# A change to a kernel

A Trainium2 kernel in raw Bass. Each change is traced through the code before it is run; then its result is given, and at the end why.

## The inputs

From the reference program:

~~~python
D_MODEL = 1024
BATCH = 1
SEQ = 1024
DEPTH = 2
GRID_W = 64
CTX_LEN = 256
N_MIXERS = 2
D_INNER = D_MODEL
HEAD_DIM = 64
N_HEADS = D_INNER // HEAD_DIM
N_FGROUPS = 8
FGROUP_DIM = D_INNER // N_FGROUPS
LORA_DECAY = 64
LORA_ICLR = 64
LORA_VRES = 32
N_DIR = 2
N_TSHIFT = 6
N_FOURIER = (DEPTH + 1) // 2
N_RWKV = DEPTH // 2
RMS_EPS = 1e-6
GN_EPS = 64e-5
kernel_name = "fnet_rwkv7_sandwich_adaln_prefix_trunk"
_drawn_inputs = setup_inputs
def setup_inputs(seed: int = 0) -> dict:
    key = jax.random.key(seed)
    ks = iter(jax.random.split(key, 40))
    nrm = lambda shape, s: jax.random.normal(next(ks), shape, jnp.float32) * s
    nv = max(N_RWKV - 1, 0)
    return {
        "x": nrm((BATCH, SEQ, D_MODEL), 1.0),
        "c": nrm((BATCH, D_MODEL), 1.0),
        "ctx": nrm((BATCH, CTX_LEN, D_MODEL), 1.0),
        "c_ctx": nrm((D_MODEL,), 1.0),
        "mod_w": nrm((DEPTH, D_MODEL, 3 * D_MODEL), D_MODEL ** -0.5),
        "mod_b": nrm((DEPTH, 3 * D_MODEL), 0.02),
        "norm_pre": 1.0 + nrm((DEPTH, D_MODEL), 0.05),
        "norm_post": 1.0 + nrm((DEPTH, D_MODEL), 0.05),
        "f_w_in": nrm((N_FOURIER, D_MODEL, 2 * D_INNER), D_MODEL ** -0.5),
        "f_w_mix": nrm((N_FOURIER, N_FGROUPS, FGROUP_DIM, FGROUP_DIM), FGROUP_DIM ** -0.5),
        "f_b_mix": nrm((N_FOURIER, D_INNER), 0.02),
        "f_w_out": nrm((N_FOURIER, D_INNER, D_MODEL), D_INNER ** -0.5),
        "r_mu": jax.random.uniform(next(ks), (N_RWKV, N_TSHIFT, D_MODEL), jnp.float32),
        "r_w_in": nrm((N_RWKV, 4, D_MODEL, D_INNER), D_MODEL ** -0.5),
        "r_w0": jax.random.uniform(next(ks), (N_RWKV, N_DIR, D_INNER), jnp.float32, minval=-3.0, maxval=0.5),
        "r_w1": nrm((N_RWKV, N_DIR, D_MODEL, LORA_DECAY), D_MODEL ** -0.5),
        "r_w2": nrm((N_RWKV, N_DIR, LORA_DECAY, D_INNER), 0.5 * LORA_DECAY ** -0.5),
        "r_a0": nrm((N_RWKV, N_DIR, D_INNER), 0.5),
        "r_a1": nrm((N_RWKV, N_DIR, D_MODEL, LORA_ICLR), D_MODEL ** -0.5),
        "r_a2": nrm((N_RWKV, N_DIR, LORA_ICLR, D_INNER), LORA_ICLR ** -0.5),
        "r_v0": nrm((nv, D_INNER), 0.5),
        "r_v1": nrm((nv, D_MODEL, LORA_VRES), D_MODEL ** -0.5),
        "r_v2": nrm((nv, LORA_VRES, D_INNER), LORA_VRES ** -0.5),
        "r_k_k": 1.0 + nrm((N_RWKV, D_INNER), 0.1),
        "r_k_a": 1.0 + nrm((N_RWKV, D_INNER), 0.1),
        "r_r_k": nrm((N_RWKV, N_HEADS, HEAD_DIM), 0.1),
        "r_ln_w": 1.0 + nrm((N_RWKV, D_INNER), 0.05),
        "r_ln_b": nrm((N_RWKV, D_INNER), 0.01),
        "r_w_out": nrm((N_RWKV, D_INNER, D_MODEL), D_INNER ** -0.5),
    }
def setup_inputs(seed=0):
    import zlib
    import numpy as np
    out = dict(_drawn_inputs(seed))
    spreads = {}
    factors = {'f_b_mix': 3.676, 'r_ln_w': 2.852, 'r_ln_b': 40.768}
    for name, (base, spread) in spreads.items():
        noise = np.random.default_rng([zlib.crc32(name.encode()), seed]).standard_normal(out[name].shape)
        drawn = base * np.exp(spread * noise) if base else spread * noise
        out[name] = __import__('jax').numpy.asarray(drawn.astype(out[name].dtype))
    for name, factor in factors.items():
        out[name] = (out[name] * factor).astype(out[name].dtype)
    return out
~~~

## The kernel

This version passes the check below. Parts that the changes do not touch are left out, as marked.

~~~python
from contextlib import ExitStack
import numpy as np
import concourse.bass as bass
from concourse import mybir
F32 = mybir.dt.float32
I32 = mybir.dt.int32
AX = mybir.AxisListType.X
ALU = mybir.AluOpType
ACT = mybir.ActivationFunctionType
P = 128
D = 1024
KT = D // P
# ... lines 13 to 15 left out
HD = 64
LORA = 64
NDIR = 2
CH = 128
NCH = T // CH
# ... lines 21 to 35 left out
def lat(a):
    return slice(CTX + a, CTX + LAT)
def build(nc, A):
    es = ExitStack()
    with es:
# ... lines 41 to 88 left out
        def mod_pre(v, l, c, done):
            v.scalar_tensor_tensor(pre_s[:, l, :, c], mod[:, l, KT:2 * KT, c], 1.0, vcol("norm_pre", l * KT, KT), ALU.add, ALU.mult).then_inc(done, 1)
        def mod_post(v, l, c, done):
            v.tensor_tensor(post_s[:, l, :, c], mod[:, l, 2 * KT:3 * KT, c], vcol("norm_post", l * KT, KT), ALU.mult).then_inc(done, 1)
        def post_diag(v, layer, c, diag, done):
            v.tensor_tensor(diag, ident[:].unsqueeze(1).broadcast_to([P, KT, P]),
                            post_s[:, layer, :, c].unsqueeze(2).broadcast_to([P, KT, P]), ALU.mult).then_inc(done, 1)
# ... lines 96 to 108 left out
        with ExitStack() as ph:
# ... lines 110 to 160 left out
            AFFINE = ((1, slice(0, CTX)), (0, slice(CTX, CTX + HALF)), (0, slice(CTX + HALF, T)))
            with nc.Block() as block:
# ... lines 163 to 281 left out
                def _(v):
                    v.memset(ps[:, 0, :], 0.0).then_inc(cleared, 1)
                    v.wait_ge(vec_in, 16)
                    v.tensor_scalar(kam[:], vcol("k_a", 0, KT), -1.0, 1.0, ALU.mult, ALU.add).then_inc(scaled, 1)
                    v.tensor_scalar(nkk[:], vcol("k_k", 0, KT), -1.0, None, ALU.mult).then_inc(scaled, 1)
                    v.wait_ge(cond_sig, 1)
                    v.tensor_tensor(cond[:].rearrange("p k c -> p c k"), vec[:, 0:2 * KT].rearrange("p (c k) -> p c k", c=2),
                                    sig[:].rearrange("p (c k) -> p c k", c=2), ALU.mult).then_inc(cond_ready, 1)
# ... lines 290 to 293 left out
                    for k in range(KT):
                        v.wait_ge(x_in[k], 16)
                        v.tensor_tensor(h0[:, k, :], xt[:, k, :], rstd[:], ALU.mult).then_inc(xn_ready, 1)
# ... lines 297 to 311 left out
                    for c, r in AFFINE:
                        for k in range(1, KT, 2):
                            v.tensor_scalar(h0[:, k, r], h0[:, k, r], pre_s[:, 0, k, c:c + 1], mod[:, 0, k, c:c + 1], ALU.mult, ALU.add).then_inc(h_dve, 1)
# ... lines 315 to 328 left out
                    def gated(g, i, a, n, z):
                        v.wait_ge(zs_out, g * 3 + i)
                        v.tensor_tensor(zb[:, 0, a:a + n], zsig[:, a:a + n], z, ALU.mult).then_inc(z_out, 1)
                    for g in range(KT):
# ... lines 333 to 378 left out
                        v.scalar_tensor_tensor(fgo[:, g, :], fb[:], vcol("f_b_mix", g), zb[:, 0, :], ALU.add, ALU.mult).then_inc(fg_out, 1)
# ... lines 380 to 498 left out
        with ExitStack() as ph:
# ... lines 500 to 517 left out
            cols = lambda t: slice(t * P, t * P + P)
            def shift_ctx(v, done, i):
# ... lines 520 to 529 left out
                v.scalar_tensor_tensor(fgo[:, :, a:b], nbc[:, :, a:b], 0.5, h[:, :, a:b], ALU.mult, ALU.subtract).then_inc(done, 1)
# ... lines 531 to 533 left out
            with nc.Block() as block:
# ... lines 535 to 668 left out
                def _(v):
                    def scaled(n):
# ... lines 671 to 675 left out
                        v.scalar_tensor_tensor(t1[n % 2][:], oband(n), rs[:, 0, n:n + 1], postb[:, cnd(ORDER[n])], ALU.mult, ALU.mult).then_inc(o_used, 1)
                    def diag(n):
# ... lines 678 to 682 left out
                        v.scalar_tensor_tensor(dg[n % 4][:], ident[:], rs[:, 1, n:n + 1], ident[:], ALU.mult, ALU.mult).then_inc(dg_ready, 1)
# ... lines 684 to 688 left out
                    def shift_right(t):
# ... lines 690 to 694 left out
                        v.scalar_tensor_tensor(fgo[:, :, cols(t)], n[:], 0.25, h, ALU.mult, ALU.subtract).then_inc(sh_done, 1)
# ... lines 696 to 699 left out
                    for n in range(NT):
# ... lines 701 to 722 left out
                        if n in (7, 8):
                            v.wait_ge(sh_done, 6)
                            for k in range(4 * (n - 7), 4 * (n - 7) + 4):
                                v.scalar_tensor_tensor(wmid[:, k, :], fgo[:, k, 512:1024], vcol("mu", 4 * KT + k), h1[:, k, 512:1024],
                                                       ALU.mult, ALU.add).then_inc(wmixed, 1)
# ... lines 728 to 734 left out
        with ExitStack() as ph:
# ... lines 736 to 743 left out
            sa = [unit(3 + 2 * u, 2).rearrange("p (d t) -> p d t", d=NDIR) for u in range(2)]
            ksum = fo[:, 2, 1, 0:LAT]
            sw, vo = [fo[:, 0], fo[:, 1]], sa
# ... lines 747 to 789 left out
            half = lambda h: slice(h * HD, (h + 1) * HD)
# ... lines 791 to 793 left out
            with nc.Block() as block:
# ... lines 795 to 906 left out
                def _(pe):
# ... lines 908 to 913 left out
                    def up(e, b):
# ... lines 915 to 923 left out
                        for d in range(NDIR):
                            r = slice(d * LORA, (d + 1) * LORA)
# ... lines 926 to 1028 left out
                def _(act):
                    def up_sigmoid(e, b):
# ... lines 1031 to 1041 left out
                        for d in range(NDIR):
                            act.activation((sw, sa)[m][j % 2][:, d, a:a + n], ps[:, 6 + d, 0:n], ACT.Sigmoid,
# ... lines 1044 to 1058 left out
                    def factor(j):
# ... lines 1060 to 1062 left out
                        for d in range(NDIR):
                            act.activation(fo[:, 0, d], sa[j % 2][:, d], ACT.Identity, scale=vcol("k_a", j), bias=kam[:, j:j + 1]).then_inc(am_ready, 1)
# ... lines 1065 to 1139 left out
                def _(g):
                    for j in range(KT):
                        g.wait_ge(k_out, j * 6 + 6)
                        g.wait_ge(am_ready, j * 2 + 2)
                        for d in range(NDIR):
                            g.tensor_tensor(fo[:, 0, d], kn[j % 2], fo[:, 0, d], ALU.mult).then_inc(kd_steps, 1)
# ... lines 1146 to 1165 left out
                def _(v):
                    def mix_in(mu_i, blks, after=None, need=None, out=xt):
                        for b, (a, n) in enumerate(blks):
# ... lines 1169 to 1171 left out
                            for k in range(KT):
                                v.scalar_tensor_tensor(out[:, k, o:o + n], dl[:, k, a:a + n], vcol("mu", mu_i * KT + k), h1[:, k, a:a + n],
                                                       ALU.mult, ALU.add).then_inc(mixed, 1)
                    def k_tile(j):
# ... lines 1176 to 1191 left out
                        for p_, i, o in banks:
                            count(v.scalar_tensor_tensor(o, i, nkk[:, j:j + 1], p_, ALU.mult, ALU.mult))
                        v.wait_ge(up_out, j * 6 + 6)
                        v.wait_ge(kk_steps, j * KK + 6)
                        for d in range(NDIR):
                            count(v.scalar_tensor_tensor(fo[:, 1, d], fo[:, 2, 0], -1.0, sa[j % 2][:, d], ALU.mult, ALU.mult))
# ... lines 1198 to 1204 left out
                    def rk_tile(i):
# ... lines 1206 to 1212 left out
                        v.scalar_tensor_tensor(four_c(rk), four_c(ro[q % 2][m]), vcol("r_k", RTILE(i)), ks[i % 2], ALU.mult, ALU.mult).then_inc(rkc, 1)
                    def bonus_out(i):
# ... lines 1215 to 1217 left out
                        v.tensor_tensor(four_c(bv), ps[:, 3:5, :].rearrange("p b (k t) -> p (b k) t", k=2), vn[i % 2], ALU.mult).then_inc(b_out, 1)
# ... lines 1219 to 1233 left out
                    def gate(q, o):
# ... lines 1235 to 1237 left out
                        v.tensor_tensor(c, gs[i], ps[:, BX[q % 2], :] if o == "21" else c, ALU.mult).then_inc(g_out, 1)
                    def mix_gate(lo, b, i):
                        v.wait_ge(p_mm, part_done(NPAIR - 1, i))
                        cols = slice(CTX + 512 * b, CTX + 512 * b + 512)
                        for k in range(lo, lo + 4):
                            v.scalar_tensor_tensor(xt[:, k, cols], dl[:, k, cols], vcol("mu", 3 * KT + k), h1[:, k, cols], ALU.mult, ALU.add).then_inc(mixed, 1)
# ... lines 1244 to 1319 left out
        NL, NH = LAT // P, KT * 2
# ... lines 1321 to 1326 left out
        every = lambda a: a.unsqueeze(2).broadcast_to([P, NH, HD])
        def load_tile(sp, n, y_in, b_in, g_in):
            tok = slice(ORDER[n] * P, ORDER[n] * P + P)
# ... lines 1330 to 1336 left out
        def centre(v, n):
            return v.scalar_tensor_tensor(heads(y[n % 2][:]), every(sm[n % 2][:]), -1.0 / HD, heads(y[n % 2][:]), ALU.mult, ALU.add)
# ... lines 1339 to 1346 left out
        def by_deviation(v, n):
            return v.tensor_tensor(heads(y[n % 2][:]), heads(y[n % 2][:]), every(sv[n % 2][:]), ALU.mult)
# ... lines 1349 to 1351 left out
        with ExitStack() as ph:
# ... lines 1353 to 1356 left out
            x1 = sb("x1", [P, NL, D])
# ... lines 1358 to 1367 left out
            with nc.Block() as block:
                @block.sync
                def _(sp):
                    sp.dma_start(x1[:], x1_d.rearrange("n p d -> p n d")).then_inc(x_in, 16)
# ... lines 1372 to 1376 left out
                    for n, t in enumerate(ORDER):
                        sp.wait_ge(res, n + 1)
                        sp.dma_start(A["out"][t], x1[:, t]).then_inc(st, 16)
# ... lines 1380 to 1446 left out
                def _(g):
                    post_diag(g, 1, 0, pd[:], pd_ready)
                    for n, t in enumerate(ORDER):
# ... lines 1450 to 1452 left out
                        g.tensor_tensor(x1[:, t], t1[n % 2][:], x1[:, t], ALU.add).then_inc(res, 1)
                @block.vector
                def _(v):
# ... lines 1456 to 1471 left out
                    def gate(n):
                        r = n % 2
                        for i in two:
                            half = slice(i * 4, i * 4 + 4)
# ... lines 1476 to 1478 left out
                            v.tensor_tensor(gl[r][:, half], gl[r][:, half], bi[r][:, half], ALU.add).then_inc(biased, 1)
                            v.wait_ge(biased, n * 2 + i + 1)
                            if n >= 2:
                                v.wait_ge(g_in[r], n // 2 * 16)
                            v.tensor_tensor(gl[r][:, half], gl[r][:, half], gi[r][:, half], ALU.mult).then_inc(gated, 1)
                    def out(n):
                        v.wait_ge(o_root, n + 1)
                        v.reciprocal(rs[:, n:n + 1], rs[:, n:n + 1]).then_inc(o_inv, 1)
                        v.wait_ge(o_inv, n + 1)
                        if n == 0:
                            v.wait_ge(pb_out, 2)
                        v.scalar_tensor_tensor(t1[n % 2][:], oband(n), rs[:, n:n + 1], pb[:], ALU.mult, ALU.mult).then_inc(o_used, 1)
                    means(1)
                    gate(0)
                    norm(1)
                    for n in range(NL + 1):
                        if n:
                            out(n - 1)
                        if n + 1 < NL:
                            gate(n + 1)
                        if n + 2 < NL:
                            means(n + 2)
                            norm(n + 2)
CK = 64
LEVELS = (2, 4, 8, 16, 32)
NMASK = 256 + 128 * len(LEVELS)
SETS = 5
REG = {"r": 0, "st": 128, "sa": 256}
PA = {"g0": 1, "g1": 2, "t2": 3, "m2": 4, "t4": 5}
PB = {"m4": 1, "t8": 2, "m8": 3, "t16": 4, "m16": 5, "t32": 6, "mt32": 7}
AA = {"n0": 1, "n1": 2, "m2": 3}
AB = {"m4": 1, "m8": 2, "m16": 3, "xt": 4}
DA = {"x0": 1, "x1": 2, "mt1": 3, "m1": 4, "t2": 5, "mt2": 6, "t4": 7}
DB = {"mt4": 1, "t8": 2, "mt8": 3, "t16": 4, "mt16": 5, "t32": 6}
LAT_ONLY = lambda n: [0, 0] + [n] * (NCH - 2)
PER = {"first": [len(PA)] * NCH, "second": [len(PB)] * NCH, "act_first": [len(AA)] * NCH, "act_second": [len(AB)] * NCH,
       "dve_first": [len(DA)] * NCH, "dve_second": [len(DB)] * NCH, "two": [2] * NCH,
       "operands": [4, 4] + [5] * (NCH - 2), "rmask": LAT_ONLY(2), "y": LAT_ONLY(2),
       "state": [2] * (NCH - 1) + [1]}
def count(per, j, cc, i):
    n = PER[per]
    full, rest = divmod(cc, NCH)
    return j * sum(n) + (full * sum(n) + sum(n[:rest]) + i)
def mirror(cc):
    c = cc % NCH
    return cc - c + (1 - c if c < 2 else NCH + 1 - c)
def scan(nc, es, sem, ps, A, fe_d, v_d, y_d, w_last, first, ones, gate_st):
    load_tile, both_ways, head_sums, centre, squares, square_sums, deviation, inverse, by_deviation = first
    ph = es.enter_context(ExitStack())
    def sb(name, shape, dt=F32):
        return ph.enter_context(nc.sbuf_tensor(name, shape, dt))
    two = range(2)
    B4 = 2 * NDIR
    own = lambda h: slice(h * HD, (h + 1) * HD)
    other = lambda h: own(1 - h)
    tab = sb("scan_tab", [P, 576])
    ident, restart = tab[:, 0:64], tab[:, 448:576]
    xmask = [tab[:, 64 + d * 192:256 + d * 192] for d in range(NDIR)]
    maskf = sb("mask_in", [P, NMASK])
    mask = sb("mask", [P, NMASK], I32)
    F = [sb(f"feat{s}", [P, 1792]) for s in two]
    cum = [sb(f"cum{s}", [P, B4, CK]) for s in two]
    E1 = [sb(f"decay{l}", [P, 272]) for l in range(SETS)]
    E3 = [sb(f"growth{s}", [P, B4, CK]) for s in two]
    bk = [sb(f"bk{s}", [P, B4, 2, CK]) for s in two]
    ar, NG, XG = ([sb(f"{n}{l}", [P, B4, 3, CK]) for l in range(SETS)] for n in ("ar", "NG", "XG"))
# ... lines 1545 to 1563 left out
    cum_ready, exp_ready, op_ready, sp_ready = sem("cum_ready"), sem("exp_ready"), sem("operands_ready"), sem("sp_ready")
    pa, pb, pr, psa, pst, py = (sem(n) for n in ("pe_first", "pe_second", "pe_r", "pe_sa", "pe_state", "pe_y"))
# ... lines 1566 to 1568 left out
    is_lat = lambda cc: cc % NCH >= 2
    par = lambda cc: cc % 2
    lng = lambda cc: cc % SETS
    trd = lambda j, cc: (j * NCH + cc) % 3
    flat = lambda t: t.rearrange("p b t -> p (b t)")
    d4 = lambda a: a.rearrange("p (d b) t -> p d b t", d=2)
# ... lines 1575 to 1577 left out
    def chunk_done(eng, j, cc):
        if is_lat(cc):
# ... lines 1580 to 1602 left out
    def decays(cc, rows, lo, ds):
        return E1[lng(cc)][rows, lo:lo + 2 * ds].rearrange("p (d x) -> p d x", d=2)
    def before(cc, rows):
        return decays(cc, rows, 0, 134)[:, :, 0:132].rearrange("p d (b y) -> p d b y", y=66)[:, :, :, 0:CK]
    def upto(cc, rows):
        return decays(cc, rows, 1, 132)[:, :, 0:132].rearrange("p d (b y) -> p d b y", y=66)[:, :, :, 0:CK]
    def pend(cc, rows):
        return decays(cc, rows, 64, 69)[:, :, 0:67:66]
    def pend_turn(c, rows, sub):
        lo, step = (64, 135) if sub == 0 else (130, 3)
        return E1[lng(c)][rows, lo:lo + step + 1:step]
    with nc.Block() as block:
        @block.sync
        def _(sp):
            sp.dma_start(tab[:], A["stab"]).then_inc(tab_in, 16)
            def load_f(j, cc):
                s = par(cc)
                ge(sp, op_ready, count("operands", j, cc - 1, 0))
                sp.dma_start(F[s][:, 0:512], fe_d[j * NCH + cc, :, 0:4].rearrange("p f t -> p (f t)")).then_inc(ld_f[s], 16)
                sp.dma_start(F[s][:, 640:1152], fe_d[j * NCH + mirror(cc), :, 3:7].rearrange("p f t -> p (f t)")).then_inc(ld_f[s], 16)
                if is_lat(cc):
                    sp.dma_start(F[s][:, 512:640], fe_d[j * NCH + cc, :, 7]).then_inc(ld_f[s], 16)
                    sp.dma_start(F[s][:, 1152:1280], fe_d[j * NCH + mirror(cc), :, 7]).then_inc(ld_f[s], 16)
            def load_v(j, cc):
                l = lng(cc)
# ... lines 1628 to 1632 left out
            def store_y(j, c):
                s = par(c)
# ... lines 1635 to 1639 left out
            def period(j, c, ahead):
                if c + 4 >= 0 and (ahead or c + 4 < NCH):
# ... lines 1642 to 1644 left out
                if c + 3 >= 0 and (ahead or c + 3 < NCH):
                    load_v(j, c + 3)
                if c >= 0 and is_lat(c):
# ... lines 1648 to 1650 left out
            for j in range(KT):
                for c in range(0 if j else -4, NCH):
                    period(j, c, j < KT - 1)
                    if j == KT - 1 and c == NCH - 3:
                        sp.wait_ge(y_st[0], KT * 256 - 64)
                        sp.wait_ge(y_st[1], KT * 256 - 128)
                        for u in two:
                            sp.wait_ge(gate_st[u], KT // 4 * 64)
                        load_tile(sp, 0, y0_in, y0_in, y0_in)
                        load_tile(sp, 1, y1_in, y1_in, y1_in)
            sp.wait_ge(wl_in, KT * 16)
            sp.wait_ge(y1_in, 48)
            for s in two:
                sp.wait_ge(y_st[s], KT * 4 * 64)
        @block.gpsimd
        def _(g):
            for l in range(SETS):
                g.memset(E1[l][:], 1.0).then_inc(decay_ones, 1)
            g.wait_ge(tab_in, 16)
            def state_scaled(j, c, sub):
                l = lng(c)
                g.wait_ge(dst, count("two", j, c, sub) + 1)
                g.tensor_tensor(SP[:], S[sub][:], pend_turn(c, slice(0, P), sub).unsqueeze(2).broadcast_to([P, NDIR, CK]), ALU.mult).then_inc(sp_ready, 1)
            def operands(j, cc):
                s, l = par(cc), lng(cc)
                every = slice(0, P)
                fe = lambda rows, lo, x: F[s][rows, lo:lo + 2 * x].rearrange("p (d x) -> p d x", d=2)[:, :, 0:P].rearrange("p d (b t) -> p d b t", b=2)
                g.wait_ge(exp_ready, count("two", j, cc, 2))
                ge(g, pa, count("first", j, cc - 2, PA["g1"]))
# ... lines 1680 to 1697 stand in the diff
        @block.scalar
        def _(act):
            act.activation(warm[:], ones[:, 0:1], ACT.Exp)
            act.wait_ge(decay_ones, SETS)
            act.wait_ge(tab_in, 16)
            def identities(s):
                for e in [MT1[s]] + [TT[k][s] for k in LEVELS]:
                    act.activation(e[:], ident.unsqueeze(1).broadcast_to([P, B4, CK]), ACT.Copy).then_inc(msk, 1)
            identities(0)
            def exps(j, cc):
                s, l = par(cc), lng(cc)
                act.wait_ge(cum_ready, count("two", j, cc, 2))
                chunk_done(act, j, cc - SETS)
                act.activation(E1[l][:, 0:264].rearrange("p (b y) -> p b y", y=66)[:, :, 1:CK + 1], cum[s][:], ACT.Exp, scale=-DECAY).then_inc(exp_ready, 1)
                ge(act, op_ready, count("operands", j, cc - 2, 2))
                act.activation(E3[s][:], cum[s][:], ACT.Exp, scale=DECAY).then_inc(exp_ready, 1)
            def first_n(j, cc, d):
                act.wait_ge(pa, count("first", j, cc, PA[f"g{d}"]))
                act.activation(gout(NG[lng(cc)], d, 0, 2), gall(0, 0, 2), ACT.Copy).then_inc(aa, 1)
            def first_m2(j, cc):
                act.wait_ge(pa, count("first", j, cc, PA["m2"]))
                act.activation(changed(M_cols[par(cc)], 2), changed(ps[:, 4, :], 2), ACT.Copy).then_inc(aa, 1)
            def second(j, cc, name):
                act.wait_ge(pb, count("second", j, cc, PB["mt32" if name == "xt" else name]))
                if name == "xt":
                    act.activation(x_cols(MT[trd(j, cc)]), x_cols(lev(5)), ACT.Copy).then_inc(ab, 1)
                else:
                    k = int(name[1:])
                    act.activation(changed(M_cols[par(cc)], k), changed(ps[:, 5, :], k), ACT.Copy).then_inc(ab, 1)
            def r(j, c, sub):
                act.wait_ge(pr, count("two", j, c, sub + 1))
                act.activation(Rs[sub][:], chain(sub, "r"), ACT.Copy).then_inc(ard, 1)
            def sa(j, c, sub):
                act.wait_ge(psa, count("two", j, c, sub + 1))
                act.activation(SA[sub][:], chain(sub, "sa"), ACT.Copy).then_inc(asa, 1)
            def y(j, c, sub):
                if sub == 0:
                    ge(act, y_st[par(c)], j * 256 + (c - 2) // 2 * 64)
                act.wait_ge(py, count("y", j, c, sub + 1))
# ... lines 1737 to 1766 stand in the diff
                    y(j, c, 1)
                if B_:
                    second(j, c + 1, "xt")
            for j in range(KT):
                for c in range(0 if j else -3, NCH):
                    period(j, c, j < KT - 1)
            act.wait_ge(y0_centred, 1)
            squares(act, 0).then_inc(y0_sq, 1)
            act.wait_ge(y0_sq_sum, 1)
            deviation(act, 0).then_inc(y0_root, 1)
        @block.vector
        def _(v):
            v.wait_ge(tab_in, 16)
            v.memset(S[0][:], 0.0).then_inc(dst, 1)
            def masks():
                v.wait_ge(mask_in, 16)
                v.tensor_copy(mask[:], maskf[:]).then_inc(mask_ready, 1)
                v.wait_ge(mask_ready, 1)
                v.wait_ge(msk, 2 * 6)
            def masked(k, cc, bank):
                lo = 256 + LEVELS.index(k) * 128
                return v.copy_predicated(changed(TT_cols[k][par(cc)], k), runs(mask[:, lo:lo + 128], k), changed(ps[:, bank, :], k))
            def cums(j, cc):
                s = par(cc)
                v.wait_ge(ld_f[s], j * 288 + (cc // NCH * 288 + 32 + cc % NCH // 2 * 64))
                ge(v, exp_ready, count("two", j, cc - 2, 2))
                v.tensor_tensor_scan(flat(cum[s][:, 0:2]), restart, F[s][:, 256:384], 0.0, ALU.mult, ALU.add).then_inc(cum_ready, 1)
                v.tensor_tensor_scan(flat(cum[s][:, 2:4])[:, ::-1], restart, F[s][:, 1024:1152][:, ::-1], 0.0, ALU.mult, ALU.add).then_inc(cum_ready, 1)
            def first_mt1(j, cc):
                s = par(cc)
                v.wait_ge(aa, count("act_first", j, cc, AA["n1"]))
                v.copy_predicated(MT1[s][:], mask[:, 0:256].rearrange("p (b t) -> p b t", b=B4), NG[lng(cc)][:, :, 0, :]).then_inc(da, 1)
            def first_m1(j, cc):
                s = par(cc)
                v.wait_ge(da, count("dve_first", j, cc, DA["mt1"]))
                v.transpose(flat(M[s]), flat(MT1[s][:])).then_inc(da, 1)
            def first_x(j, cc, d):
                n = 3 if is_lat(cc) else 2
                v.wait_ge(pa, count("first", j, cc, PA[f"g{d}"]))
                v.tensor_tensor(gout(XG[lng(cc)], d, 0, n), gall(1, 0, n), xmask[d][:, 0:n * CK].unsqueeze(1).broadcast_to([P, 2, n * CK]), ALU.mult).then_inc(da, 1)
            def first_r(j, cc, d):
                v.wait_ge(aa, count("act_first", j, cc, AA[f"n{d}"]))
                v.tensor_tensor(gout(NG[lng(cc)], d, 2, 3), gall(0, 2, 3), xmask[d][:, 128:192].unsqueeze(1).broadcast_to([P, 2, CK]), ALU.mult).then_inc(drm, 1)
            def first_t(j, cc, k):
                v.wait_ge(pa, count("first", j, cc, PA[f"t{k}"]))
                masked(k, cc, 4).then_inc(da, 1)
            def first_mt2(j, cc):
                v.wait_ge(aa, count("act_first", j, cc, AA["m2"]))
                v.transpose(flat(MT[trd(j, cc)][:]), flat(M[par(cc)])).then_inc(da, 1)
            def second_t(j, cc, k):
                v.wait_ge(pb, count("second", j, cc, PB[f"t{k}"]))
                masked(k, cc, 5).then_inc(db, 1)
            def second_mt(j, cc, k):
                v.wait_ge(ab, count("act_second", j, cc, AB[f"m{k}"]))
                v.transpose(flat(MT[trd(j, cc)][:]), flat(M[par(cc)])).then_inc(db, 1)
            def state(j, c, sub):
                if c == NCH - 1 and sub == 1:
                    v.wait_ge(psa, count("two", j, c, 2))
                    v.memset(S[0][:], 0.0).then_inc(dst, 1)
                    return
                v.wait_ge(sp_ready, count("state", j, c, sub + 1))
                v.wait_ge(pst, count("state", j, c, sub + 1))
                v.tensor_tensor(S[1 - sub][:], chain(sub, "st"), SP[:], ALU.add).then_inc(dst, 1)
            def period(j, c, ahead):
                A_, B_, Q_ = c + 2 >= 0 and (ahead or c + 2 < NCH), c + 1 >= 0 and (ahead or c + 1 < NCH), c >= 0
                if ahead or c + 3 < NCH:
# ... lines 1833 to 1869 stand in the diff
                    period(j, c, j < KT - 1)
            v.wait_ge(y0_in, 48)
            both_ways(v, 0).then_inc(y0_sum, 1)
            v.wait_ge(y0_sum, 1)
            head_sums(v, 0).then_inc(y0_means, 1)
            v.wait_ge(y0_means, 1)
            centre(v, 0).then_inc(y0_centred, 1)
            v.wait_ge(y0_sq, 1)
            square_sums(v, 0).then_inc(y0_sq_sum, 1)
            v.wait_ge(y0_root, 1)
            inverse(v, 0).then_inc(y0_inv, 1)
            v.wait_ge(y0_inv, 1)
            by_deviation(v, 0).then_inc(y0_normed, 1)
            v.wait_ge(y0_normed, 1)
        @block.tensor
        def _(pe):
            pairs = [(d, h) for d in range(NDIR) for h in two]
            def products(j, cc, d):
                s, l = par(cc), lng(cc)
                n = 3 if is_lat(cc) else 2
                if d == 0:
                    pe.wait_ge(op_ready, count("operands", j, cc + 1, 0))
                    ge(pe, aa, count("act_first", j, cc - 1, AA["n1"]))
                    ge(pe, da, count("dve_first", j, cc - 1, DA["x1"]))
                    ge(pe, drm, count("rmask", j, cc, 0))
                else:
                    pe.wait_ge(aa, count("act_first", j, cc, AA["n0"]))
                    pe.wait_ge(da, count("dve_first", j, cc, DA["x0"]))
                    ge(pe, drm, count("rmask", j, cc, 1 if is_lat(cc) else 0))
                for b in two:
                    i = 2 * d + b
                    for h in two:
                        o = own(h)
                        pe.matmul(gp(o, 0, b, n), bk[s][o, i, h, :], ar[l][o, i, 0:n, :], start=True, stop=True)
                    for h in two:
                        o = own(h)
                        mm = pe.matmul(gp(other(h), 1, b, n), bk[s][o, i, 1 - h, :], ar[l][o, i, 0:n, :], start=True, stop=True)
                mm.then_inc(pa, 1)
# ... lines 1908 to 1913 left out
            def t2(j, cc):
                s = par(cc)
                pe.wait_ge(da, count("dve_first", j, cc, DA["m1"]))
                ge(pe, da, count("dve_first", j, cc - 1, DA["t4"]))
                level(lev(4), NG[lng(cc)][:, :, 0, :], M[s], pa)
            def m2(j, cc):
                s = par(cc)
                pe.wait_ge(da, count("dve_first", j, cc, DA["t2"]))
                level(lev(4), MT1[s], TT[2][s], pa)
            def t4(j, cc):
                s = par(cc)
                pe.wait_ge(aa, count("act_first", j, cc, AA["m2"]))
                level(lev(4), NG[lng(cc)][:, :, 0, :], M[s], pa)
            def m4(j, cc):
                s = par(cc)
                pe.wait_ge(da, count("dve_first", j, cc, DA["t4"]))
                ge(pe, ab, count("act_second", j, cc - 1, AB["xt"]))
                level(lev(5), MT[trd(j, cc)], TT[4][s], pb)
            def t(j, cc, k):
                s = par(cc)
                pe.wait_ge(ab, count("act_second", j, cc, AB[f"m{k // 2}"]))
                level(lev(5), NG[lng(cc)][:, :, 0, :], M[s], pb)
            def m(j, cc, k):
                s = par(cc)
                pe.wait_ge(db, count("dve_second", j, cc, DB[f"t{k}"]))
                level(lev(5), MT[trd(j, cc)], TT[k][s], pb)
            def mt32(j, cc):
                s = par(cc)
# ... lines 1942 to 1949 left out
            def v_of_a(j, nx, d):
                c, sub = nx
                i = at(sub, d)
                for h in two:
                    pe.matmul(chain(sub, "r")[own(h), d, :], XG[lng(c)][other(h), i, 0, :], V[lng(c)][other(h), i, :], start=d == 0, stop=False, skip_group_check=True)
            def v_of_k(j, nx, d):
                c, sub = nx
                i = at(sub, d)
                for h in two:
                    mm = pe.matmul(chain(sub, "st")[own(h), d, :], XG[lng(c)][other(h), i, 1, :], V[lng(c)][other(h), i, :], start=False, stop=False, skip_group_check=True)
                return mm
            def v_of_r(j, nx, d):
                c, sub = nx
                i = at(sub, d)
                for h in two:
                    pe.matmul(ybank(sub)[own(h), d, :], XG[lng(c)][other(h), i, 2, :], V[lng(c)][other(h), i, :], start=d == 0, stop=False, skip_group_check=True)
            def v_ready(j, cc):
                pe.wait_ge(ld_v[lng(cc)], j * 128 + (cc // NCH * 128 + 64 + cc % NCH // SETS * 64))
                pe.wait_ge(da, count("dve_first", j, cc, DA["x1"]))
# ... lines 1969 to 1977 left out
            def a_state(j, c, sub):
# ... lines 1979 to 1984 left out
                for d in range(NDIR):
                    for h in two:
                        o = own(h)
                        mm = pe.matmul(chain(sub, "r")[o, d, :], ar[lng(c)][o, at(sub, d), 0, :], S[sub][o, d, :], start=False, stop=True, skip_group_check=True)
# ... lines 1989 to 1991 left out
            def r_state(j, c, sub):
                nx = following(j, c, sub)
                for d in range(NDIR):
                    if is_lat(c):
                        for h in two:
                            o = own(h)
                            pe.matmul(ybank(sub)[o, d, :], ar[lng(c)][o, at(sub, d), 2, :], S[sub][o, d, :], start=False, stop=False, skip_group_check=True)
                    if nx and has_state(nx):
                        v_of_k(j, nx, d)
            def sa(j, c, sub):
                nx = following(j, c, sub)
                pe.wait_ge(ard, count("two", j, c, sub + 1))
                if sub == 0:
                    pe.wait_ge(ab, count("act_second", j, c, AB["xt"]))
                ride = nx and is_lat(nx[0])
                if ride:
                    last = nx[0] - 1
                    ge(pe, ay, count("y", j, last, nx[1] + 1 if is_lat(last) else 0))
                for d in range(NDIR):
                    for h in two:
                        o = own(h)
                        mm = pe.matmul(chain(sub, "sa")[o, d, :], MT[trd(j, c)][o, at(sub, d), :], Rs[sub][o, d, :], start=False, stop=True, skip_group_check=True)
                    if ride:
                        v_of_r(j, nx, d)
                mm.then_inc(psa, 1)
            def b_state(j, c, sub):
                pe.wait_ge(asa, count("two", j, c, sub + 1))
                if not has_state((c, sub)):
                    return
                for d, h in pairs:
                    o = own(h)
                    mm = pe.matmul(chain(sub, "st")[o, d, :], NG[lng(c)][o, at(sub, d), 1, :], SA[sub][o, d, :], start=False, stop=True, skip_group_check=True)
                mm.then_inc(pst, 1)
            def y(j, c, sub):
                if sub == 0:
                    pe.wait_ge(drm, count("rmask", j, c, 2))
                for d, h in pairs:
                    o = own(h)
                    mm = pe.matmul(ybank(sub)[o, d, :], NG[lng(c)][o, at(sub, d), 2, :], SA[sub][o, d, :], start=False, stop=True, skip_group_check=True)
                mm.then_inc(py, 1)
            def period(j, c, ahead):
                A_, B_, Q_ = c + 2 >= 0 and (ahead or c + 2 < NCH), c + 1 >= 0 and (ahead or c + 1 < NCH), c >= 0
                a, b = c + 2, c + 1
# ... lines 2035 to 2057 stand in the diff
                if B_:
                    t(j, b, 16)
                if Q_:
                    sa(j, c, 1)
                if A_:
                    t2(j, a)
                if B_:
# ... lines 2065 to 2076 stand in the diff
                    mt32(j, b)
                if j == 0 and c == -1:
                    v_alone(j, (0, 0))
            pe.wait_ge(tab_in, 16)
            for j in range(KT):
                for c in range(0 if j else -2, NCH):
                    period(j, c, j < KT - 1)
    ph.close()
def kernel(x, c, ctx, c_ctx, mod_w, mod_b, norm_pre, norm_post, f_w_in, f_w_mix, f_b_mix, f_w_out,
           r_mu, r_w_in, r_w0, r_w1, r_w2, r_a0, r_a1, r_a2, r_v0, r_v1, r_v2,
           r_k_k, r_k_a, r_r_k, r_ln_w, r_ln_b, r_w_out):
    import concourse.bacc as bacc
    from concourse.bass_utils import run_bass_kernel_spmd
    n = lambda a: np.asarray(a)
    cols = lambda a: n(a).reshape(-1, P).T
    slabs = lambda w, e: np.ascontiguousarray(n(w).reshape(KT, P, e, P).transpose(2, 1, 0, 3))
    rows_of = lambda w: np.ascontiguousarray(w.reshape(KT, P, D).transpose(1, 0, 2))
    vec = np.ascontiguousarray(np.concatenate([cols(a) for a in (
        c, c_ctx, n(mod_b)[0], n(mod_b)[1], norm_pre, norm_post, f_b_mix, r_mu, r_w0, r_a0, r_k_k, r_k_a, r_r_k, r_ln_w, r_ln_b)], axis=1))
    ang = lambda a, b, m: 2 * np.pi * ((np.outer(np.arange(a), np.arange(b)) % m) / m)
    cg = ang(P, P, P)
    ctab = np.stack([np.cos(cg), np.sin(cg)], axis=1) / np.sqrt(P)
    QUART = HALF // 2
    tg = ang(QUART, HALF + 1, LAT)
    ct, st = np.cos(tg) / np.sqrt(LAT), np.sin(tg) / np.sqrt(LAT)
    st[0] = np.sin(np.pi * np.arange(HALF + 1) / 2) / np.sqrt(LAT)
    both = lambda a, b: np.stack([a, b], axis=1).reshape(2, P, 2, -1).transpose(1, 0, 2, 3)
    teven, todd = both(ct[:, 0::2], np.sin(tg[:, 0::2]) / np.sqrt(LAT)), both(ct[:, 1::2], st[:, 1::2])
    xg = ang(P, CTX, CTX)
    tctx = np.stack([np.cos(xg), -np.sin(xg)], axis=1) / np.sqrt(CTX)
# ... lines 2107 to 2143 left out
~~~

## The check

Each version is built for the chip and then run in the instruction-level simulator with its race detector on. The run must end, and the outputs must be finite and agree with the reference within bounds. A version can fail by a data race, a semaphore race, a deadlock, NaN or inf, wrong values, a read of memory that it has not written, or a refusal by the build. The simulator fills memory that was never written with NaN and refuses most reads of bytes that still belong to an earlier tile.

## Change 1, to the kernel above

~~~diff
--- before.py
+++ after.py
@@ -1680,18 +1680,24 @@
                 for slot, lo in ((0, 128), (1, 0)):
                     g.tensor_tensor(d4(bk[s][:, :, slot, :]), fe(every, lo, 768), d4(E3[s][:]), ALU.mult).then_inc(op_ready, 1)
                 chunk_done(g, j, cc - SETS)
-                g.tensor_tensor(d4(ar[l][:, :, 0, :]), fe(every, 384, 256), before(cc, every), ALU.mult).then_inc(op_ready, 1)
+                if is_lat(cc):
+                    g.tensor_tensor(d4(ar[l][:, :, 2, :]), fe(every, 512, 640), upto(cc, every), ALU.mult).then_inc(op_ready, 1)
                 g.tensor_tensor(d4(ar[l][:, :, 1, :]), d4(ident.unsqueeze(1).broadcast_to([P, B4, CK])),
                                 pend(cc, every).unsqueeze(3).broadcast_to([P, 2, 2, CK]), ALU.mult).then_inc(op_ready, 1)
-                if is_lat(cc):
-                    g.tensor_tensor(d4(ar[l][:, :, 2, :]), fe(every, 512, 640), upto(cc, every), ALU.mult).then_inc(op_ready, 1)
+            def last_operand(j, cc):
+                s, l = par(cc), lng(cc)
+                every = slice(0, P)
+                g.tensor_tensor(d4(ar[l][:, :, 0, :]), F[s][:, 384:896].rearrange("p (d x) -> p d x", d=2)[:, :, 0:P].rearrange("p d (b t) -> p d b t", b=2), before(cc, every), ALU.mult).then_inc(op_ready, 1)
             def period(j, c, ahead):
+                coming = ahead or c + 3 < NCH
                 if c >= 0:
                     state_scaled(j, c, 0)
-                    if c < NCH - 1:
-                        state_scaled(j, c, 1)
-                if ahead or c + 3 < NCH:
+                if coming:
                     operands(j, c + 3)
+                if 0 <= c < NCH - 1:
+                    state_scaled(j, c, 1)
+                if coming:
+                    last_operand(j, c + 3)
             for j in range(KT):
                 for c in range(0 if j else -3, NCH):
                     period(j, c, j < KT - 1)
@@ -1737,30 +1743,29 @@
                 act.activation(turn(sub, Y[par(c)]), ybank(sub), ACT.Copy).then_inc(ay, 1)
             def period(j, c, ahead):
                 A_, B_, Q_ = c + 2 >= 0 and (ahead or c + 2 < NCH), c + 1 >= 0 and (ahead or c + 1 < NCH), c >= 0
+                if Q_:
+                    r(j, c, 0)
+                if A_:
+                    first_n(j, c + 2, 0)
                 if B_:
                     second(j, c + 1, "m4")
                 if Q_:
-                    r(j, c, 0)
+                    sa(j, c, 0)
                 if ahead or c + 3 < NCH:
                     exps(j, c + 3)
                 if j == 0 and c == -2:
                     identities(1)
                 if A_:
-                    first_n(j, c + 2, 0)
-                if Q_:
-                    sa(j, c, 0)
+                    first_n(j, c + 2, 1)
                 if B_:
                     second(j, c + 1, "m8")
-                if A_:
-                    first_n(j, c + 2, 1)
                 if Q_ and is_lat(c):
                     y(j, c, 0)
                 if Q_:
                     r(j, c, 1)
+                    sa(j, c, 1)
                 if B_:
                     second(j, c + 1, "m16")
-                if Q_:
-                    sa(j, c, 1)
                 if A_:
                     first_m2(j, c + 2)
                 if Q_ and is_lat(c):
@@ -1833,37 +1838,34 @@
                     cums(j, c + 3)
                 if j == 0 and c == -2:
                     masks()
+                if A_:
+                    first_x(j, c + 2, 0)
+                if A_ and is_lat(c + 2):
+                    first_r(j, c + 2, 0)
                 if B_:
                     second_mt(j, c + 1, 4)
-                if A_:
-                    first_x(j, c + 2, 0)
-                    if is_lat(c + 2):
-                        first_r(j, c + 2, 0)
-                if B_:
                     second_t(j, c + 1, 8)
                 if Q_:
                     state(j, c, 0)
-                if B_:
-                    second_mt(j, c + 1, 8)
                 if A_:
-                    first_x(j, c + 2, 1)
                     first_mt1(j, c + 2)
                     first_m1(j, c + 2)
                 if B_:
+                    second_mt(j, c + 1, 8)
                     second_t(j, c + 1, 16)
                 if A_:
-                    if is_lat(c + 2):
-                        first_r(j, c + 2, 1)
                     first_t(j, c + 2, 2)
+                    first_x(j, c + 2, 1)
+                if B_:
+                    second_mt(j, c + 1, 16)
+                if A_ and is_lat(c + 2):
+                    first_r(j, c + 2, 1)
                 if Q_:
                     state(j, c, 1)
                 if B_:
-                    second_mt(j, c + 1, 16)
+                    second_t(j, c + 1, 32)
                 if A_:
                     first_mt2(j, c + 2)
-                if B_:
-                    second_t(j, c + 1, 32)
-                if A_:
                     first_t(j, c + 2, 4)
             for j in range(KT):
                 for c in range(0 if j else -3, NCH):
@@ -2035,23 +2037,23 @@
                 lat = Q_ and is_lat(c)
                 if Q_:
                     a_state(j, c, 0)
-                    r_state(j, c, 0)
+                if A_:
+                    products(j, a, 0)
                 if B_:
                     m4(j, b)
-                if A_:
-                    products(j, a, 0)
                 if Q_:
+                    r_state(j, c, 0)
                     sa(j, c, 0)
                 if B_:
                     t(j, b, 8)
+                if A_:
+                    products(j, a, 1)
                 if Q_:
                     b_state(j, c, 0)
+                if B_:
+                    m(j, b, 8)
                 if lat:
                     y(j, c, 0)
-                if B_:
-                    m(j, b, 8)
-                if A_:
-                    products(j, a, 1)
                 if Q_:
                     a_state(j, c, 1)
                     r_state(j, c, 1)
@@ -2065,12 +2067,12 @@
                     m(j, b, 16)
                 if Q_:
                     b_state(j, c, 1)
-                if lat:
-                    y(j, c, 1)
                 if A_:
                     m2(j, a)
                 if B_:
                     t(j, b, 32)
+                if lat:
+                    y(j, c, 1)
                 if A_:
                     t4(j, a)
                 if B_:
~~~

### Trace

1. The hunks, in order.
- Pool: `operands` now issues the bk pair, then `ar` slot 2 (lat only), then slot 1. Slot 0 moves to `last_operand`. `state_scaled(j, c, 1)` now falls between the two. Touches `ar`, `F`, `E1`, `SP`, `op_ready`, `sp_ready`.
- ACT: `r(j,c,0)` and `first_n(·,0)` move ahead of `second m4`; `first_n(·,1)` goes before `m8`; `sa(·,1)` goes before `m16`. Touches `aa`, `ab`, `ard`, `asa`.
- DVE: `first_x(·,0)` and `first_r(·,0)` move ahead of `second_mt 4`. `first_mt1` and `first_m1` move up, and `first_x(·,1)` moves down past `first_t(·,2)`. Touches `da`, `db`, `drm`, `XG`, `MT1`, `M`.
- PE: `products` 0 before `m4`, `r_state` after it; `products` 1 before `b_state`; `m 8` before `y 0`; `y 1` after `t 32`. Touches `pa`, `pb`, `psa`, `py` and the banks.

2. Pool, new operand. `F[s][:, 384:896]` is written out where `fe(every, 384, 256)` gave `384:384 + 2*256`, so the bytes are the same, with the same `d`/`b`/`t` split. `last_operand` defines its own `s, l, every`. The instruction is an SBUF-only `tensor_tensor` on Pool, and the Trainium skill bars that engine from PSUM. Legal.

3. Pool, counts. Is `op_ready` still 4 per context chunk and 5 per lat chunk? Two bk, one or no slot 2, slot 1, slot 0: 4 or 5, which matches `"operands": [4, 4] + [5] * (NCH - 2)`. `exps` waits for `count("operands", j, cc - 2, 2)`, which still names the two bk reads of `E3`. `load_f` and `products` wait on whole chunks (`cc - 1, 0` and `cc + 1, 0`), so the last operand is included wherever it stands. The `sp_ready` order stays sub 0, then sub 1. The slot order is closed by these whole-chunk waits.

4. ACT, counts. `aa` per chunk: `first_n` 0, `first_n` 1, `first_m2`, giving 1, 2, 3 as in `AA`. `ab`: m4, m8, m16, xt, as in `AB`. These tables still hold.

5. PE, counts. `pa`: products 0, products 1, t2, m2, t4, which is `PA`. `pb` keeps m4, t8, m8, t16, m16, t32, mt32 from the printed order. These hold too.

6. DVE, counts. `db`: mt4, t8, mt8, t16, mt16, t32, as in `DB`. Now `da`, whose incrementing lines are `first_x`, `first_mt1`, `first_m1`, `first_t` and `first_mt2`, seven per chunk. The table is `DA = {"x0": 1, "x1": 2, "mt1": 3, "m1": 4, "t2": 5, "mt2": 6, "t4": 7}`, and no hunk touches it. The old DVE order was x0, x1, mt1, m1, t2, mt2, t4, which fits. The new order is x0, mt1, m1, t2, x1, mt2, t4, so values 2 to 5 now mean different instructions. Do the waits by name still get what they ask for, or can one never be met?

7. The waits on these names:
- `first_m1`: `v.wait_ge(da, count("dve_first", j, cc, DA["mt1"]))`, base + 3, on DVE itself.
- PE `t2`: `DA["m1"]`, base + 4.
- PE `m2`: `DA["t2"]`, base + 5.
- `v_ready` and the next chunk's `products` 0: `DA["x1"]`, base + 2.

In `first_m1`, the increments that DVE has issued before the wait are x0 (1) and mt1 (2). The next `da` increment on that queue is `first_m1`'s own transpose, behind the wait. Another engine incrementing `da` would be needed to reach 3. The table has seven entries, `PER` gives `len(DA)` per chunk, and the seven DVE lines already supply them all; no printed line elsewhere increments `da`.

8. First trips, to see whether that wait is actually reached. Take j = 0.
- c = -3: SP has issued its load of `F` for cc = 0 at c = -4; DVE runs `cums(0, 0)`, `cum_ready` 2; ACT runs `exps(0, 0)`, `exp_ready` 2; Pool runs `operands(0, 0)` and `last_operand(0, 0)`. cc = 0 is a context chunk, so `op_ready` reaches 4.
- c = -2: `A_` is true with cc = 0, `B_` and `Q_` false. PE `products(0, 0, 0)` waits for `op_ready` 4, runs, `pa` = 1.
- ACT now does `first_n(0, 0, 0)` first: `pa` ≥ 1 is met, `aa` = 1. Then `exps(0, 1)` needs `cum_ready` 4, supplied by DVE's `cums(0, 1)` at the head of its period. Then `identities(1)` brings `msk` to 12.
- DVE: `masks()` waits for `msk` 12. ACT reaches it without needing any later DVE step, since `first_n(·,0)` needs only PE. Passed.
- DVE `first_x(0, 0, 0)`: `pa` ≥ 1, done, `da` = 1. Chunk 0 is not lat, so no `first_r`.
- PE `products(0, 0, 1)`: `aa` ≥ 1 and `da` ≥ 1 are met, `pa` = 2.
- ACT `first_n(0, 0, 1)`: `pa` ≥ 2 met, `aa` = 2.
- DVE `first_mt1(0, 0)`: `aa` ≥ 2 met, `da` = 2.
- DVE `first_m1(0, 0)`: needs `da` ≥ 3. `da` is 2. `first_x(0, 0, 1)`, which would once have made the second, now stands after it on the same queue.

DVE stops here for good.

9. Can anything else move past it? PE's next instruction is `t2(0, 0)`, which wants `da` ≥ 4: stuck. ACT's next in this period is `first_m2`, which wants `pa` at `PA["m2"]`, that is 4, after t2: stuck. Pool can finish chunk 1, then waits for `exp_ready` of chunk 2, which ACT does not reach. SP then waits on `op_ready`. All five queues halt.

10. Could a race be met sooner? Before the stop, only chunk 0's products, one mask multiply, two copies, `mt1` and chunk 1's early operands have run. `first_n` keeps its `pa` waits, `first_mt1` keeps `aa` = n1 over both directions of `NG`, `products` 1 keeps its `aa` and `da` waits, and the Pool writes of chunk 1 go to other slots (`s` = 1, `l` = 1). `gp`, `gall` and `gout` are left out, so their banks cannot be checked, but the waits on them are unchanged in these trips. The moved `y` and `b_state` instructions need `Q_`, which is false until c = 0.

11. A later effect, for ranking only: with `DA["x1"]` = 2 now meaning mt1, the wait in `v_ready` would name the wrong instruction. That would need DVE to pass chunk 0, which it does not.

12. Weighing. The certain fault on every schedule is `first_m1` waiting for `da` 3 on its own queue with only 2 ever issued before it, on the very first chunk. The other stale `DA` numbers lie behind it. The forecast is a hang.

Verdict before the run: it deadlocks (chance of passing: 2 in 100).

### Result

The version deadlocked.

~~~text
DeadlockException: Deadlock detected!
simulate(): machine quiescent with 57 timeline(s) still parked — deadlock:
  core 0 I-13088: parked on SemWait { wait: SyncWait { sync_type: semaphore, id: 143, ant_name: Some("dve_first"), wait_mode: sem_ge_imm, wait_value: Some(4), wait_reg: None }, receive_overhead_ns: 29 }
  core 0 I-5421: parked on SemWait { wait: SyncWait { sync_type: semaphore, id: 127, ant_name: Some("operands_ready"), wait_mode: sem_ge_imm, wait_value: Some(13), wait_reg: None }, receive_overhead_ns: 0 }
  core 0 I-6516: parked on SemWait { wait: SyncWait { sync_type: semaphore, id: 126, ant_name: Some("exp_ready"), wait_mode: sem_ge_imm, wait_value: Some(6), wait_reg: None }, receive_overhead_ns: 8 }
[cut]
~~~

## Trying a fix

Steps 6 to 8 found it: `dve_first` 4 is PE's `t2(0, 0)`, `exp_ready` 6 Pool's `operands(0, 2)`, `operands_ready` 13 SP's `load_f(0, 4)`. The cut message omits `first_m1`'s wait for 3. `DA` must number the new order; this also mends `v_ready` and `m2`.

~~~diff
--- before.py
+++ after.py
@@ -1509,5 +1509,5 @@
 AA = {"n0": 1, "n1": 2, "m2": 3}
 AB = {"m4": 1, "m8": 2, "m16": 3, "xt": 4}
-DA = {"x0": 1, "x1": 2, "mt1": 3, "m1": 4, "t2": 5, "mt2": 6, "t4": 7}
+DA = {"x0": 1, "mt1": 2, "m1": 3, "t2": 4, "x1": 5, "mt2": 6, "t4": 7}
 DB = {"mt4": 1, "t8": 2, "mt8": 3, "t16": 4, "mt16": 5, "t32": 6}
 LAT_ONLY = lambda n: [0, 0] + [n] * (NCH - 2)
~~~

`first_m1` now waits for 2, PE `t2` for 3 and `m2` for 4, each issued before it is needed. `x1` at 5 needs only `products` 1 and the earlier `t2`, so the next chunk's `products` and `v_ready` cannot close a cycle. Seven increments per chunk remain. The risk is a race that the hang hid in the moved PE and Pool steps, where bank helpers and `chunk_done` are partly left out; the printed waits cover the moves. Chance of passing: 87 in 100.

The patched version passed the check.

The run confirms the cause, that the reordered queues finish, and that the check finds no second fault; the patched version was not run on a chip. The patch cures, giving up no part of the change.

"`x1` at 5 needs only `products` 1 and the earlier `t2`" is false: `second_mt` 8 and `second_t` 16 also precede it in the DVE queue. That the 13 belongs to `load_f(0, 4)` rests on a left-out call.

## Why change 1 failed

A wait on a counting semaphore names a number, not an instruction; the rule comes from the code: a wait whose number only an increment queued behind it can reach never ends. Before the change the order of the DVE calls and the numbers in `DA` were the same list, so every wait by name was right. A chip would hang too (not run): the Trainium skill's page on debugging hangs lists unsatisfiable semaphore waits as a cause, and its PSUM page calls VectorE's queue strict FIFO.

The trace in hindsight. The forecast was right. Step 7 with step 8 decided it. Step 12 leaves out a second circle: past `first_m1`, PE `t2` at 4 would wait for the increment of `first_t(0, 0, 2)`, which itself waits for PE `t2`. The new `DA` ends both.

Step 10 is false in "only chunk 0's products, one mask multiply, two copies, `mt1` and chunk 1's early operands have run". Chunk 0's operands, the `exps`, the `cums`, the identities and the mask copy ran too. Chunk 1's operands likely finished, as step 9 says: SP's load of chunk 4 waits for 13 and stands behind the load of chunk 3, which needs 8, that is 4 + 4.

The words `machine quiescent` bear out step 9's halt. Step 10 leaves the banks of left-out `gp`, `gall` and `gout` open; the patched version's pass shows no fault there in the simulator. Step 11's wrong number is absent from the patched version, where `x1` is 5.

To carry over. When instructions that increment a shared counting semaphore are reordered on one engine, recount the table that turns their names into wait values, and look first for a wait on the same queue whose number is now reached only by an increment behind it, then for one on another queue whose number is reached only by an instruction that waits for that queue.
